# A change to a kernel

A Trainium2 kernel in raw Bass for eight cores. Each change is traced through the code before it is run; then its result is given, and at the end why.

## The inputs

From the reference program:

~~~python
D_MODEL = 2048
BATCH = 8
SEQ = 2048
DEPTH = 2
N_META = 16
MLSTM_W = D_MODEL // 2
CONV_W = D_MODEL - MLSTM_W
MLSTM_HEADS = 4
DV = MLSTM_W // MLSTM_HEADS
DQK = DV // 2
QK_W = MLSTM_HEADS * DQK
CHUNK = 64
CONV_K = 3
D_FF = -(-8 * D_MODEL // (3 * 256)) * 256
GATE_CAP = 15.0
EPS = 1e-6
SPLIT_SIZES = (QK_W, QK_W, MLSTM_W, MLSTM_W, MLSTM_HEADS, MLSTM_HEADS, CONV_W, CONV_W, CONV_W)
D_IN = sum(SPLIT_SIZES)
kernel_name = "hymba_mlstm_shortconv_swiglu"
def setup_inputs(seed: int = 0) -> dict:
    key = jax.random.key(seed)
    ks = jax.random.split(key, 14)
    nrm = lambda k, shape, s: jax.random.normal(k, shape, jnp.float32) * s
    gain = lambda k, shape: 1.0 + 0.02 * jax.random.normal(k, shape, jnp.float32)
    b_i = nrm(ks[4], (DEPTH, MLSTM_HEADS), 0.1)
    b_f = 3.0 + nrm(ks[5], (DEPTH, MLSTM_HEADS), 0.5)
    return {
        "x": nrm(ks[0], (BATCH, SEQ, D_MODEL), 1.0),
        "meta_tokens": nrm(ks[1], (N_META, D_MODEL), 1.0),
        "norm_mix_w": gain(ks[2], (DEPTH, D_MODEL)),
        "w_in": nrm(ks[3], (DEPTH, D_MODEL, D_IN), D_MODEL ** -0.5),
        "b_gates": jnp.concatenate([b_i, b_f], axis=-1),
        "conv_w": nrm(ks[6], (DEPTH, CONV_K, CONV_W), CONV_K ** -0.5),
        "mlstm_norm_w": gain(ks[7], (DEPTH, MLSTM_W)),
        "w_out": nrm(ks[8], (DEPTH, D_MODEL, D_MODEL), D_MODEL ** -0.5),
        "norm_ffn_w": gain(ks[9], (DEPTH, D_MODEL)),
        "w_gate": nrm(ks[10], (DEPTH, D_MODEL, D_FF), D_MODEL ** -0.5),
        "w_up": nrm(ks[11], (DEPTH, D_MODEL, D_FF), D_MODEL ** -0.5),
        "w_down": nrm(ks[12], (DEPTH, D_FF, D_MODEL), D_FF ** -0.5),
        "norm_final_w": gain(ks[13], (D_MODEL,)),
    }
~~~

## The kernel

This version passes the check below.

~~~python
from contextlib import ExitStack
import numpy as np
import concourse.bass as bass
import concourse.mybir as mybir
from concourse.bass_utils import run_bass_kernel_spmd
F32 = mybir.dt.float32
BF16 = mybir.dt.bfloat16
AF = mybir.ActivationFunctionType
ALU = mybir.AluOpType
D = 2048
KC = 16
NH = 4
DQK = 128
DV = 256
DFF = 5632
NX = 1024
NM = 16
T = NX + NM
EPS = 1e-6
GATE_CAP = 15.0
ENGS = ("sync", "scalar", "vector", "gpsimd", "tensor")
C_NMW, C_NFW, C_NFIN, C_MNW, C_CVW, C_BG, NCOLS = 0, 32, 64, 80, 96, 144, 160
FF_BLOCKS = [(0, 15), (15, 15), (30, 14)]
GROUPS = [[(0, 348), (348, 346), (694, 346)], [(0, 512), (512, 512)]]
X_GROUPS = [(NM, 512), (NM + 512, 512)]
SEGS = [0, NM, 348, 512, 528, 694, T]
CHUNKS = [[(0, NM)] + [(NM + 128 * i, 128) for i in range(8)], [(128 * i, 128) for i in range(8)]]
NSLOT = 4
PLANS = [
    [("v", 0), ("qk", 0), ("v", 1), ("qk", 1), ("og", 0), ("conv", 0), ("og", 1), ("qk", 2), ("v", 2), ("og", 2),
     ("conv", 1), ("qk", 3), ("v", 3), ("og", 3), ("conv", 2), ("conv", 3)],
    [("v", 0), ("qk", 0), ("og", 0), ("v", 1), ("qk", 1), ("conv", 0), ("og", 1), ("qk", 2), ("v", 2), ("og", 2),
     ("qk", 3), ("v", 3), ("og", 3), ("conv", 1), ("conv", 2), ("conv", 3)],
]
SLOT_COLS = 256
V0_COLS = SLOT_COLS + 8
class Buf:
    __slots__ = ("name", "w", "rs", "excl")
    def __init__(self, name, excl=False):
        self.name = name
        self.w = None
        self.rs = []
        self.excl = excl
class Op:
    __slots__ = ("eng", "fn", "deps", "dma_key", "signal", "count", "group")
    def __init__(self, eng, fn, dma_key, group):
        self.eng = eng
        self.fn = fn
        self.deps = []
        self.dma_key = dma_key
        self.signal = dma_key is not None
        self.count = None
        self.group = group
class Prog:
    def __init__(self):
        self.ops = {e: [] for e in ENGS}
    def op(self, eng, fn, reads=(), writes=(), dma_key=None, group=None):
        o = Op(eng, fn, dma_key, group)
        deps = {}
        def add(p):
            if p is None:
                return
            if p.eng == "tensor" and eng == "tensor":
                return
            if group is not None and p.group == group:
                return
            deps[id(p)] = p
        for r in reads:
            add(r.w)
            if r.excl:
                for rd in r.rs:
                    if rd.eng != eng:
                        add(rd)
        for w in writes:
            add(w.w)
            for rd in w.rs:
                add(rd)
        for w in writes:
            w.w = o
            w.rs = []
        for r in reads:
            if dma_key is None:
                r.rs = [rd for rd in r.rs if rd.eng != eng or rd.dma_key is not None]
            r.rs.append(o)
        deps.pop(id(o), None)
        o.deps = list(deps.values())
        for p in o.deps:
            p.signal = True
        self.ops[eng].append(o)
        return o
    def dma_keys(self):
        ks = set()
        for e in ENGS:
            for o in self.ops[e]:
                if o.dma_key is not None:
                    ks.add(o.dma_key)
        return sorted(ks)
    def emit(self, sems):
        cnt = {}
        for e in ENGS:
            for o in self.ops[e]:
                if not o.signal:
                    continue
                key = ("dma", o.dma_key) if o.dma_key is not None else ("eng", e)
                cnt[key] = cnt.get(key, 0) + (16 if o.dma_key is not None else 1)
                o.count = (key, cnt[key])
        def run(e):
            def body(engobj):
                seen = {}
                for o in self.ops[e]:
                    need = {}
                    for p in o.deps:
                        k, v = p.count
                        if seen.get(k, 0) >= v:
                            continue
                        if need.get(k, 0) < v:
                            need[k] = v
                    for k, v in need.items():
                        engobj.wait_ge(sems[k], v)
                        seen[k] = v
                    ins = o.fn(engobj)
                    if o.signal:
                        k, v = o.count
                        ins.then_inc(sems[k], 16 if k[0] == "dma" else 1)
            return body
        return {e: run(e) for e in ENGS}
def heads_layout():
    q0, k0, v0, o0, g0, u0, b0, c0 = 0, 512, 1024, 2048, 3072, 3080, 4104, 5128
    def cols_of(base, i, w):
        return np.arange(base + i * w, base + (i + 1) * w)
    def qk(h):
        return np.concatenate([cols_of(q0, h, 128), cols_of(k0, h, 128)])
    def v(h):
        return cols_of(v0, h, 256)
    def og(h):
        return cols_of(o0, h, 256)
    def conv(p):
        a, b = 2 * p, 2 * p + 1
        return [np.concatenate([cols_of(u0, a, 128), cols_of(c0, a, 128)]),
                np.concatenate([cols_of(b0, a, 128), cols_of(u0, b, 128)]),
                np.concatenate([cols_of(c0, b, 128), cols_of(b0, b, 128)])]
    at = {"qk": qk, "v": v, "og": og}
    v0g = np.concatenate([v(0), np.arange(g0, g0 + 8)])
    rest = []
    for kind, i in PLANS[0]:
        if (kind, i) != ("v", 0):
            rest += conv(i) if kind == "conv" else [at[kind](i)]
    return v0g, rest
def build_nc():
    nc = bass.Bass("TRN2", target_bir_lowering=False)
    def din(name, shape):
        return nc.dram_tensor(name, shape, F32, kind="ExternalInput").ap()
    x_d = din("x", [2 * NX, D])
    meta_d = din("meta", [NM, D])
    w_v0_d = din("w_v0", [2, 128, KC * V0_COLS])
    w_in_d = din("w_in", [2, 23, 128, KC * SLOT_COLS])
    w_out_d = din("w_out", [2, 8, 128, KC * SLOT_COLS])
    w_gu_d = din("w_gu", [2, 44, 128, KC * SLOT_COLS])
    w_dn_d = [din(f"w_dn{i}", [2, 8, 128, nb * SLOT_COLS]) for i, (tb, nb) in enumerate(FF_BLOCKS)]
    cols_d = din("cols", [128, NCOLS])
    cst_d = din("cst", [128, 512])
    out_d = nc.dram_tensor("out", [2 * NX, D], F32, kind="ExternalOutput").ap()
    cst_s = [nc.dram_tensor(f"cst_keep{l}", [128, NH * (DV + 1)], F32, kind="Internal").ap() for l in range(2)]
    P = Prog()
    es = ExitStack()
    with es:
        sb = lambda name, shape, dt: es.enter_context(nc.sbuf_tensor(name, shape, dt))
        hT = sb("hT", [128, KC, T], F32)
        hb = sb("hb", [128, KC, T], BF16)
        mx = sb("mx", [128, KC, T], BF16)
        wb = [sb(f"wb{i}", [128, KC * (V0_COLS if i == 0 else SLOT_COLS)], BF16) for i in range(NSLOT)]
        QK_N = 2 * 2 * T
        VT_N = 2 * 9 * (DV + 2)
        qv = sb("qv", [128, QK_N + VT_N], BF16)
        SW = 516
        scr = sb("scr", [128, 3, SW], F32)
        rrow = sb("rrow", [128, T], F32)
        acc = sb("acc", [128, T], F32)
        rcol = sb("rcol", [128, 9], F32)
        ssq = sb("ssq", [128, 9], F32)
        cst = sb("cst_sb", [128, 384], F32)
        cols = sb("cols_sb", [128, NCOLS], F32)
        ident_bf = sb("ident_bf", [128, 128], BF16)
        U_bf = sb("U_bf", [128, 128], BF16)
        eps_col = sb("eps_col", [128, 1], F32)
        one_col = sb("one_col", [128, 1], F32)
        graw = sb("graw", [128, 9, 8], F32)
        gth = sb("gth", [128, 9, 8], F32)
        gli = sb("gli", [128, 9, 4], F32)
        glf = sb("glf", [128, 9, 4], F32)
        gcol = sb("gcol", [128, 9, 4], F32)
        bcol = sb("bcol", [128, 9, 4], F32)
        gres = sb("gres", [128, 9, 4], F32)
        glf3 = sb("glf3", [128, 3, 9, 4], BF16)
        cstate = sb("cstate", [128, NH, DV + 1], F32)
        cbf = sb("cbf", [128, DV + 2], BF16)
        ctail = sb("ctail", [128, 16, 2], F32)
        ebc = sb("ebc", [128, 128], F32)
        tmpm = sb("tmpm", [128, 128], F32)
        atm = sb("atm", [128, 128], F32)
        swt = sb("swt", [128, 128], BF16)
        qtil = sb("qtil", [128, 128], BF16)
        ktil = sb("ktil", [128, 128], BF16)
        hmn = sb("hmn", [128, DV], BF16)
        ep = sb("ep", [128, 8], F32)
        banks = [es.enter_context(nc.psum_tensor(f"bank{i}", [128, 512], F32)) for i in range(8)]
        ident_f = cst[:, 0:128]
        maskneg = cst[:, 128:256]
        ones_f = cst[:, 256:384]
        def grid(name, n, m):
            return [[Buf(f"{name}{i}_{j}") for j in range(m)] for i in range(n)]
        b_hT, b_hb, b_mx = grid("hT", KC, 6), grid("hb", KC, 6), grid("mx", KC, 6)
        b_wb = [Buf(f"wb{i}") for i in range(NSLOT)]
        b_qk, b_vt = [Buf("qk0"), Buf("qk1")], [Buf("vt0"), Buf("vt1")]
        b_scr = [Buf(f"scr{i}") for i in range(3)]
        b_r = [Buf(f"r{g}") for g in range(6)]
        b_acc = [Buf(f"acc{g}") for g in range(6)]
        b_rcol = [Buf(f"rcol{c}") for c in range(9)]
        b_bank = [Buf(f"bank{i}", excl=True) for i in range(8)]
        b_cst, b_cols, b_idb, b_ub, b_eps = Buf("cst"), Buf("cols"), Buf("idb"), Buf("ub"), Buf("eps")
        b_graw, b_gth, b_gli, b_glf, b_gcol, b_bcol, b_gres, b_glf3 = (
            Buf(n) for n in ("graw", "gth", "gli", "glf", "gcol", "bcol", "gres", "glf3"))
        b_cstate = [Buf(f"cst{i}") for i in range(NH)]
        b_keep = [Buf("keep0"), Buf("keep1")]
        b_cbf, b_ctail = Buf("cbf"), [Buf(f"ctail{i}") for i in range(16)]
        b_ebc, b_tmpm, b_atm, b_swt, b_qtil, b_ktil, b_hmn, b_ep = (
            Buf(n) for n in ("ebc", "tmpm", "atm", "swt", "qtil", "ktil", "hmn", "ep"))
        def mm(out, lhsT, rhs, start, stop, reads, writes):
            P.op("tensor", lambda e: e.matmul(out, lhsT=lhsT, rhs=rhs, start=start, stop=stop), reads, writes)
        def tr(out, in_, ident, reads, writes):
            P.op("tensor", lambda e: e.transpose(out, in_, ident), reads, writes)
        def act(out, in_, func, reads, writes, bias=None, scale=None, accum_out=None):
            kw = {}
            if bias is not None:
                kw["bias"] = bias
            if scale is not None:
                kw["scale"] = scale
            if accum_out is not None:
                kw["accum_out"] = accum_out
            P.op("scalar", lambda e: e.activation(out, in_, func, **kw), reads, writes)
        def tt(out, in0, in1, op, reads, writes):
            P.op("vector", lambda e: e.tensor_tensor(out, in0, in1, op), reads, writes)
        def stt(out, in0, scalar, in1, op0, op1, reads, writes):
            P.op("vector", lambda e: e.scalar_tensor_tensor(out, in0, scalar, in1, op0, op1), reads, writes)
        def ts(out, in0, s1, s2, op0, op1, reads, writes):
            if s2 is None:
                P.op("vector", lambda e: e.tensor_scalar(out, in0, s1, None, op0), reads, writes)
            else:
                P.op("vector", lambda e: e.tensor_scalar(out, in0, s1, s2, op0, op1), reads, writes)
        def cp(out, in_, reads, writes, eng="vector"):
            if eng == "scalar":
                act(out, in_, AF.Copy, reads, writes)
            else:
                P.op("vector", lambda e: e.tensor_copy(out, in_), reads, writes)
        def memset(ap, val, writes):
            P.op("vector", lambda e: e.memset(ap, val), (), writes)
        def dma(eng, out, in_, reads, writes, key):
            P.op(eng, lambda e: e.dma_start(out=out, in_=in_), reads, writes, dma_key=key)
        stream = []
        for hf in range(2):
            for l in range(2):
                place, n = {}, 0
                for what in PLANS[0][1:]:
                    place[what] = n
                    n += 3 if what[0] == "conv" else 1
                stream.append((w_v0_d[l], KC * V0_COLS))
                for what in PLANS[l][1:]:
                    for i in range(3 if what[0] == "conv" else 1):
                        stream.append((w_in_d[l, place[what] + i], KC * SLOT_COLS))
                stream += [(w_out_d[l, i], KC * SLOT_COLS) for i in range(8)]
                for bi, (tb, nb) in enumerate(FF_BLOCKS):
                    stream += [(w_gu_d[l, tb + j], KC * SLOT_COLS) for j in range(nb)]
                    stream += [(w_dn_d[bi][l, i], nb * SLOT_COLS) for i in range(8)]
        wst = {"use": 0, "load": 0}
        def wfetch():
            i = wst["load"]
            if i < len(stream):
                s = i % NSLOT
                src, n = stream[i]
                dma("gpsimd", wb[s][:, 0:n], src, (), [b_wb[s]], f"wb{s}")
                wst["load"] = i + 1
        def wuse(width=SLOT_COLS):
            s = wst["use"] % NSLOT
            wst["use"] += 1
            return (lambda k, off, n: wb[s][:, k * width + off:k * width + off + n]), b_wb[s]
        ring = {"i": 0, "set": [0, 1, 2, 3, 4]}
        def next_bank():
            st = ring["set"]
            b = st[ring["i"] % len(st)]
            ring["i"] += 1
            return b
        pend = {"later": [], "steps": None, "credit": 0.0, "rate": 0.0}
        def after(n, fn):
            pend["later"].append([n, fn])
        def run_later(every=False):
            due = []
            for item in pend["later"]:
                item[0] -= 1
                if item[0] <= 0 or every:
                    due.append(item)
            pend["later"] = [i for i in pend["later"] if i not in due]
            for item in due:
                item[1]()
        at = {"og": -1, "qk": -1, "v": -1, "A": -1, "B": -1, "s": 0}
        def step_ready():
            nch, s = len(cur["chunks"]), at["s"]
            if pend["steps"] is None:
                return False
            t0, n = cur["chunks"][(s - 2) % nch]
            ok_c = s < 2 or at["og"] >= len(cur["groups"]) * ((s - 2) // nch) + over(t0, n)[-1]
            ok_b = not 1 <= s <= NH * nch or at["v"] >= (s - 1) // nch
            ok_a = s >= NH * nch or at["qk"] >= s // nch
            return ok_a and ok_b and ok_c
        def run_step():
            if next(pend["steps"], None) is None:
                pend["steps"] = None
            at["s"] += 1
        def steps_until(what, h):
            while at[what] < h:
                assert step_ready()
                run_step()
                pend["credit"] -= 1.0
        def tick(weight=1.0):
            run_later()
            if pend["steps"] is not None:
                pend["credit"] = min(pend["credit"] + pend["rate"] * weight, 3.0)
                while pend["credit"] >= 1.0 and step_ready():
                    pend["credit"] -= 1.0
                    run_step()
        cur = {"hf": 0, "groups": GROUPS[0], "chunks": CHUNKS[0]}
        def segs(t0, n):
            return [i for i in range(len(SEGS) - 1) if t0 < SEGS[i + 1] and SEGS[i] < t0 + n]
        def on(bufs, g):
            return [bufs[i] for i in segs(*cur["groups"][g])]
        def over(t0, n):
            return [g for g, (a, m) in enumerate(cur["groups"]) if t0 < a + m and a < t0 + n]
        def unit(wap, bw, off, src, bsrc, order, g):
            t0, tn = cur["groups"][g]
            b = next_bank()
            for i, k in enumerate(order):
                mm(banks[b][:, 0:tn], wap(k, off, 128), src[:, k, t0:t0 + tn], i == 0, i == len(order) - 1,
                   [bw] + on(bsrc[k], g), [b_bank[b]])
            return b
        ALLK = list(range(KC))
        def norm_row(g):
            t0, tn = cur["groups"][g]
            b = next_bank()
            mm(banks[b][:, 0:tn], ones_f, acc[:, t0:t0 + tn], True, True, [b_cst] + on(b_acc, g), [b_bank[b]])
            act(rrow[:, t0:t0 + tn], banks[b][:, 0:tn], AF.Ln, [b_bank[b], b_eps], on(b_r, g), bias=eps_col[:, 0:1], scale=1.0 / D)
            act(rrow[:, t0:t0 + tn], rrow[:, t0:t0 + tn], AF.Exp, on(b_r, g), on(b_r, g), scale=-0.5)
        def norm_col(g):
            cs = [c for c, (t0, n) in enumerate(cur["chunks"]) if over(t0, n) and over(t0, n)[-1] == g]
            b = next_bank()
            for c in cs:
                t0, n = cur["chunks"][c]
                mm(banks[b][0:n, c:c + 1], acc[:, t0:t0 + n], ones_f[:, 0:1], True, True,
                   [b_cst] + [b_acc[i] for i in segs(t0, n)], [b_bank[b]])
            parts = [[c] for c in cs if cur["chunks"][c][1] < 128] + [[c for c in cs if cur["chunks"][c][1] == 128]]
            for p in parts:
                if not p:
                    continue
                n = cur["chunks"][p[0]][1]
                o, bf = rcol[0:n, p[0]:p[-1] + 1], [b_rcol[c] for c in p]
                act(o, banks[b][0:n, p[0]:p[-1] + 1], AF.Ln, [b_bank[b], b_eps], bf, bias=eps_col[0:n, 0:1], scale=1.0 / D)
                act(o, o, AF.Exp, bf, bf, scale=-0.5)
        def residual(f, g, b, wcol, final):
            t0, tn = cur["groups"][g]
            h = hT[:, f, t0:t0 + tn]
            tt(h, banks[b][:, 0:tn], h, ALU.add, [b_bank[b]], on(b_hT[f], g))
            if wcol is None:
                return
            a = acc[:, t0:t0 + tn]
            if f == 0:
                act(a, h, AF.Square, on(b_hT[f], g), on(b_acc, g))
            else:
                si = (f * len(cur["groups"]) + g) % 3
                sq = scr[:, si, 0:tn]
                act(sq, h, AF.Square, on(b_hT[f], g), [b_scr[si]])
                tt(a, a, sq, ALU.add, [b_scr[si]], on(b_acc, g))
            w = cols[:, wcol + f:wcol + f + 1]
            if final:
                act(h, h, AF.Copy, [b_cols], on(b_hT[f], g), scale=w)
            else:
                act(hb[:, f, t0:t0 + tn], h, AF.Copy, [b_cols] + on(b_hT[f], g), on(b_hb[f], g), scale=w)
        def stage(j):
            return mx[:, 4 * j:4 * j + 4, :].rearrange("p a b -> p (a b)").bitcast(F32), [b for k in range(4 * j, 4 * j + 4) for b in b_mx[k]]
        def qv_stage(j):
            return qv[:, 4096 * j:4096 * (j + 1)].bitcast(F32), b_qk + b_vt
        def fetch_x(hf, c, st, bst, key):
            t0, n = CHUNKS[hf][c]
            if hf == 0 and c == 0:
                src = meta_d[:, :]
            else:
                r0 = hf * NX + 128 * (c - (1 if hf == 0 else 0))
                src = x_d[r0:r0 + 128, :]
            dma("gpsimd" if hf == 0 else "sync", st[0:n, 0:D], src, (), bst, key)
        def load_tile(c, st, bst, wcol):
            t0, n = cur["chunks"][c]
            gs = segs(t0, n)
            junk = scr[:, :, :].rearrange("p a b -> p (a b)").bitcast(BF16)
            act(junk[0:n, 0:D], st[0:n, 0:D], AF.Square, bst, b_scr + [b_rcol[c]], accum_out=ssq[0:n, c:c + 1])
            o = rcol[0:n, c:c + 1]
            act(o, ssq[0:n, c:c + 1], AF.Ln, [b_rcol[c], b_eps], [b_rcol[c]], bias=eps_col[0:n, 0:1], scale=1.0 / D)
            act(o, o, AF.Exp, [b_rcol[c]], [b_rcol[c]], scale=-0.5)
            for kq in range(4):
                b = next_bank()
                for j in range(4):
                    k = 4 * kq + j
                    tr(banks[b][:, n * j:n * j + n], st[0:n, 128 * k:128 * k + 128], ident_f[0:n, 0:n],
                       bst + [b_cst], [b_bank[b]])
                pv = banks[b][:, 0:4 * n].rearrange("p (a b) -> p a b", a=4)
                ks = range(4 * kq, 4 * kq + 4)
                cp(hT[:, 4 * kq:4 * kq + 4, t0:t0 + n], pv, [b_bank[b]], [b_hT[k][g] for k in ks for g in gs],
                   eng="scalar" if kq % 2 else "vector")
                wv = cols[:, wcol + 4 * kq:wcol + 4 * kq + 4].unsqueeze(2).broadcast_to([128, 4, n])
                tt(hb[:, 4 * kq:4 * kq + 4, t0:t0 + n], pv, wv, ALU.mult, [b_bank[b], b_cols],
                   [b_hb[k][g] for k in ks for g in gs])
            if c > 0:
                row_of(c - 1)
        def row_of(c):
            t0, n = cur["chunks"][c]
            gs = segs(t0, n)
            b = next_bank()
            tr(banks[b][:, 0:n], rcol[0:n, c:c + 1].broadcast_to([n, 128]), ident_f[0:n, 0:n], [b_rcol[c], b_cst], [b_bank[b]])
            cp(rrow[:, t0:t0 + n], banks[b][:, 0:n], [b_bank[b]], [b_r[g] for g in gs])
        def store_tile(hf, groups, i, st, bst, key):
            c = i + (1 if hf == 0 else 0)
            t0, n = CHUNKS[hf][c]
            gs = segs(t0, n)
            for kq in range(4):
                b = next_bank()
                for j in range(4):
                    k = 4 * kq + j
                    tr(banks[b][:, 128 * j:128 * j + 128], hT[:, k, t0:t0 + 128], ident_f,
                       [b_hT[k][g] for g in gs] + [b_cst], [b_bank[b]])
                o = st[:, 512 * kq:512 * kq + 512]
                if kq % 2:
                    act(o, banks[b][:, :], AF.Copy, [b_bank[b], b_rcol[c]], bst, scale=rcol[:, c:c + 1])
                else:
                    ts(o, banks[b][:, :], rcol[:, c:c + 1], None, ALU.mult, None, [b_bank[b], b_rcol[c]], bst)
            r0 = hf * NX + 128 * i
            dma("sync", out_d[r0:r0 + 128, :], st[:, 0:D], bst, (), key)
        qk_v = qv[:, 0:QK_N].rearrange("p (h s t) -> p h s t", h=2, s=2)
        vt = qv[:, QK_N:QK_N + VT_N].rearrange("p (h c d) -> p h c d", h=2, c=9)
        def v_unit(h, wap, bw, width, c, l):
            par = h % 2
            steps_until("B", h - 2)
            if c == len(cur["chunks"]) - 1:
                at["v"] = h
            t0, n = cur["chunks"][c]
            gs = segs(t0, n)
            b = next_bank()
            for k in range(KC):
                mm(banks[b][0:n, 0:width], hb[:, k, t0:t0 + n], wap(k, 0, width), k == 0, k == KC - 1,
                   [b_hb[k][g] for g in gs] + [bw], [b_bank[b]])
            act(vt[0:n, par, c, 0:DV], banks[b][0:n, 0:DV], AF.Copy, [b_bank[b], b_rcol[c]], [b_vt[par]],
                scale=rcol[0:n, c:c + 1])
            if width > SLOT_COLS:
                stt(graw[0:n, c, :], banks[b][0:n, DV:DV + 8], rcol[0:n, c:c + 1], cols[0:n, C_BG + 8 * l:C_BG + 8 * l + 8],
                    ALU.mult, ALU.add, [b_bank[b], b_rcol[c], b_cols], [b_graw])
            tick(0.75)
        def qk_units(h, wap, bw, g):
            par = h % 2
            steps_until("A", h - 2)
            if g == len(cur["groups"]) - 1:
                at["qk"] = h
            t0, tn = cur["groups"][g]
            b = unit(wap, bw, 0, hb, b_hb, ALLK, g)
            stt(qk_v[:, par, 0, t0:t0 + tn], banks[b][:, 0:tn], DQK ** -0.5, rrow[:, t0:t0 + tn], ALU.mult, ALU.mult,
                [b_bank[b]] + on(b_r, g), [b_qk[par]])
            tick()
            b = unit(wap, bw, 128, hb, b_hb, ALLK, g)
            tt(qk_v[:, par, 1, t0:t0 + tn], banks[b][:, 0:tn], rrow[:, t0:t0 + tn], ALU.mult, [b_bank[b]] + on(b_r, g), [b_qk[par]])
            tick()
        def og_slot(h):
            wap, bw = wuse()
            for g, (t0, tn) in enumerate(cur["groups"]):
                for j in range(2):
                    b = unit(wap, bw, 128 * j, hb, b_hb, ALLK, g)
                    s = scr[:, 2 - j, 0:tn]
                    tt(s, banks[b][:, 0:tn], rrow[:, t0:t0 + tn], ALU.mult, [b_bank[b]] + on(b_r, g), [b_scr[2 - j]])
                    if j == 1:
                        for jj in range(2):
                            act(mx[:, 2 * h + jj, t0:t0 + tn], scr[:, 2 - jj, 0:tn], AF.Sigmoid, [b_scr[2 - jj]], on(b_mx[2 * h + jj], g))
                        at["og"] = len(cur["groups"]) * h + g
                    tick()
            wfetch()
        def conv_pair(l, hf, p):
            ws = [wuse()]
            for cc in range(2):
                c = 2 * p + cc
                ws.append(wuse())
                at = [(0, 0), (0, 128), (1, 0)] if cc == 0 else [(1, 128), (2, 0), (2, 128)]
                (u_s, u_o), (c_s, c_o), (b_s, b_o) = at
                wc = [cols[:, C_CVW + l * 24 + j * 8 + c:C_CVW + l * 24 + j * 8 + c + 1] for j in range(3)]
                for g, (t0, tn) in enumerate(cur["groups"]):
                    ai = g % 2
                    a, bA = scr[:, ai, :], b_scr[ai]
                    cb, bC = scr[:, 2, 0:tn], b_scr[2]
                    r2, r1 = acc[:, t0:t0 + tn], rrow[:, t0:t0 + tn]
                    b = unit(ws[u_s][0], ws[u_s][1], u_o, hb, b_hb, ALLK, g)
                    if g > 0:
                        pn = cur["groups"][g - 1][1]
                        cp(a[:, 0:2], scr[:, 1 - ai, pn:pn + 2], [b_scr[1 - ai]], [bA])
                    elif hf == 0:
                        memset(a[:, 0:2], 0.0, [bA])
                    else:
                        cp(a[:, 0:2], ctail[:, l * 8 + c, :], [b_ctail[l * 8 + c]], [bA])
                    tt(a[:, 2:2 + tn], banks[b][:, 0:tn], r2, ALU.mult, [b_bank[b]] + on(b_acc, g), [bA])
                    tick()
                    b = unit(ws[c_s][0], ws[c_s][1], c_o, hb, b_hb, ALLK, g)
                    tt(a[:, 2:2 + tn], banks[b][:, 0:tn], a[:, 2:2 + tn], ALU.mult, [b_bank[b]], [bA])
                    tick()
                    b = unit(ws[b_s][0], ws[b_s][1], b_o, hb, b_hb, ALLK, g)
                    ts(cb, a[:, 2:2 + tn], wc[2], None, ALU.mult, None, [bA, b_cols], [bC])
                    stt(cb, a[:, 1:1 + tn], wc[1], cb, ALU.mult, ALU.add, [bA, b_cols], [bC])
                    stt(cb, a[:, 0:tn], wc[0], cb, ALU.mult, ALU.add, [bA, b_cols], [bC])
                    if hf == 0 and g == len(cur["groups"]) - 1:
                        cp(ctail[:, l * 8 + c, :], a[:, tn:tn + 2], [bA], [b_ctail[l * 8 + c]])
                    tt(cb, cb, r1, ALU.mult, on(b_r, g), [bC])
                    tt(mx[:, 8 + c, t0:t0 + tn], banks[b][:, 0:tn], cb, ALU.mult, [b_bank[b], bC], on(b_mx[8 + c], g))
                    tick()
                if cc == 0:
                    wfetch()
            wfetch()
            wfetch()
        def gates_chain():
            act(gth[:, :, :], graw[:, :, :], AF.Tanh, [b_graw], [b_gth], scale=1.0 / GATE_CAP)
            ts(gli[:, :, :], gth[:, :, 0:4], GATE_CAP, None, ALU.mult, None, [b_gth], [b_gli])
            act(glf[:, :, :], gth[:, :, 4:8], AF.Exp, [b_gth], [b_glf], scale=-GATE_CAP)
            act(glf[:, :, :], glf[:, :, :], AF.Ln, [b_glf, b_eps], [b_glf], bias=one_col[:, 0:1])
            ts(glf[:, :, :], glf[:, :, :], -1.0, None, ALU.mult, None, [b_glf], [b_glf])
            ts(glf3[:, 0, :, :], glf[:, :, :], 1.0, None, ALU.mult, None, [b_glf], [b_glf3])
            tt(gres[:, :, :], glf[:, :, :], glf3[:, 0, :, :], ALU.subtract, [b_glf, b_glf3], [b_gres])
            ts(glf3[:, 1, :, :], gres[:, :, :], 1.0, None, ALU.mult, None, [b_gres], [b_glf3])
            tt(gres[:, :, :], gres[:, :, :], glf3[:, 1, :, :], ALU.subtract, [b_glf3], [b_gres])
            ts(glf3[:, 2, :, :], gres[:, :, :], 1.0, None, ALU.mult, None, [b_gres], [b_glf3])
        def gates_sum():
            b = next_bank()
            for c, (t0, n) in enumerate(cur["chunks"]):
                for i3 in range(3):
                    mm(banks[b][0:n, 4 * c:4 * c + 4], U_bf[0:n, 0:n], glf3[0:n, i3, c, :], i3 == 0, i3 == 2,
                       [b_ub, b_glf3], [b_bank[b]])
            nch = len(cur["chunks"])
            c0 = 0
            if cur["chunks"][0][1] < 128:
                n = cur["chunks"][0][1]
                cp(bcol[0:n, 0, :], banks[b][0:n, 0:4], [b_bank[b]], [b_bcol])
                c0 = 1
            cp(bcol[:, c0:nch, :], banks[b][:, 4 * c0:4 * nch].rearrange("p (a b) -> p a b", b=4), [b_bank[b]], [b_bcol])
            tt(gcol[:, 0:nch, :], gli[:, 0:nch, :], bcol[:, 0:nch, :], ALU.subtract, [b_gli, b_bcol], [b_gcol])
        def mlstm_steps(l, hf):
            MBA, MBN, MBC = 5, 6, 7
            bA, bN, bC = b_bank[MBA], b_bank[MBN], b_bank[MBC]
            Bbc_r = banks[MBA][:, 0:128]
            kps_r = banks[MBA][:, 128:192].bitcast(BF16)
            ST_r = banks[MBA][:, 256:384]
            hmT_r = [banks[MBA][:, 384 + 64 * j:448 + 64 * j].bitcast(BF16) for j in range(2)]
            num_r = banks[MBN]
            dC_r = banks[MBC]
            chunks, groups = cur["chunks"], cur["groups"]
            todo = [(h, c) for h in range(NH) for c in range(len(chunks))]
            ns = len(todo)
            if hf > 0:
                cp(cbf[:, 0:DV + 1], cstate[:, 0, :], [b_cstate[0]], [b_cbf], eng="scalar")
            for s in range(ns + 2):
                hasC, hasB, hasA = 0 <= s - 2 < ns, 0 <= s - 1 < ns, s < ns
                if hasB:
                    hB, cB = todo[s - 1]
                    if cB == len(chunks) - 1:
                        at["B"] = hB
                    nB = chunks[cB][1]
                    pB = hB % 2
                    firstB = (hf == 0 and cB == 0)
                    vB = vt[0:nB, pB, cB, 0:DV + 1]
                    if not firstB:
                        mm(num_r[0:nB, 0:DV + 1], qtil[:, 0:nB], cbf[:, 0:DV + 1], True, False, [b_qtil, b_cbf], [bN])
                    mm(num_r[0:nB, 0:DV + 1], swt[0:nB, 0:nB], vB, firstB, True, [b_swt, b_vt[pB]], [bN])
                    mm(dC_r[:, 0:DV + 1], ktil[0:nB, :], vB, True, True, [b_ktil, b_vt[pB]], [bC])
                if hasA:
                    hA, cA = todo[s]
                    if cA == len(chunks) - 1:
                        at["A"] = hA
                    tA, nA = chunks[cA]
                    pA = hA % 2
                    firstA = (hf == 0 and cA == 0)
                    qA, kA = qk_v[:, pA, 0, tA:tA + nA], qk_v[:, pA, 1, tA:tA + nA]
                    tr(Bbc_r[:, 0:nA], bcol[0:nA, cA, hA:hA + 1].broadcast_to([nA, 128]), ident_f[0:nA, 0:nA], [b_bcol, b_cst], [bA])
                    mm(ST_r[0:nA, 0:nA], kA, qA, True, True, [b_qk[pA]], [bA])
                    tr(kps_r[0:nA, :], kA, ident_bf[:, :], [b_qk[pA], b_idb], [bA])
                if hasC:
                    hC, cC = todo[s - 2]
                    tC, nC = chunks[cC]
                    gC = segs(tC, nC)
                    for j in range(2):
                        tr(hmT_r[j][:, 0:nC], hmn[0:nC, 128 * j:128 * j + 128], ident_bf[0:nC, 0:nC], [b_hmn, b_idb], [bA])
                if hasA:
                    stt(tmpm[0:nA, 0:nA], Bbc_r[0:nA, 0:nA], gcol[0:nA, cA, hA:hA + 1], maskneg[0:nA, 0:nA], ALU.add, ALU.add,
                        [bA, b_gcol, b_cst], [b_tmpm])
                if hasB:
                    cst_h = cstate[:, hB, :]
                    if firstB:
                        cp(cst_h, dC_r[:, 0:DV + 1], [bC], [b_cstate[hB]])
                    else:
                        stt(cst_h, cst_h, ebc[:, nB - 1:nB], dC_r[:, 0:DV + 1], ALU.mult, ALU.add, [b_ebc, bC], [b_cstate[hB]])
                if hasA:
                    act(atm[0:nA, 0:nA], tmpm[0:nA, 0:nA], AF.Exp, [b_tmpm], [b_atm])
                    act(ebc[:, 0:nA], Bbc_r[:, 0:nA], AF.Exp, [bA], [b_ebc])
                    tt(swt[0:nA, 0:nA], ST_r[0:nA, 0:nA], atm[0:nA, 0:nA], ALU.mult, [bA, b_atm], [b_swt])
                    ts(ktil[0:nA, :], kps_r[0:nA, :], atm[0:nA, nA - 1:nA], None, ALU.mult, None, [bA, b_atm], [b_ktil])
                if hasB:
                    n = nB
                    act(ep[0:n, 1:2], num_r[0:n, DV:DV + 1], AF.Square, [bN], [b_ep])
                    act(hmn[0:n, :], num_r[0:n, 0:DV], AF.Square, [bN], [b_hmn, b_ep], accum_out=ep[0:n, 0:1])
                    if cB + 1 < len(chunks):
                        cp(cbf[:, 0:DV + 1], cst_h, [b_cstate[hB]], [b_cbf], eng="scalar")
                    elif hf > 0 and hB + 1 < NH:
                        cp(cbf[:, 0:DV + 1], cstate[:, hB + 1, :], [b_cstate[hB + 1]], [b_cbf], eng="scalar")
                if hasC:
                    nw = C_MNW + l * 8 + 2 * hC
                    for j in range(2):
                        o = mx[:, 2 * hC + j, tC:tC + nC]
                        stt(o, hmT_r[j][:, 0:nC], cols[:, nw + j:nw + j + 1], o, ALU.mult, ALU.mult,
                            [bA, b_cols], [b_mx[2 * hC + j][g] for g in gC])
                if hasB:
                    ts(ep[0:n, 2:3], ep[0:n, 1:2], 1.0, EPS, ALU.max, ALU.mult, [b_ep], [b_ep])
                if hasA and not firstA:
                    tt(qtil[:, 0:nA], qA, ebc[:, 0:nA], ALU.mult, [b_qk[pA], b_ebc], [b_qtil])
                if hasB:
                    act(ep[0:n, 4:5], ep[0:n, 0:1], AF.Ln, [b_ep], [b_ep], scale=1.0 / DV, bias=ep[0:n, 2:3])
                    act(ep[0:n, 5:6], ep[0:n, 4:5], AF.Exp, [b_ep], [b_ep], scale=-0.5)
                    act(hmn[0:n, :], num_r[0:n, 0:DV], AF.Copy, [bN, b_ep], [b_hmn], scale=ep[0:n, 5:6])
                yield s
        def square_rows():
            for g, (t0, tn) in enumerate(cur["groups"]):
                r1 = rrow[:, t0:t0 + tn]
                tt(acc[:, t0:t0 + tn], r1, r1, ALU.mult, on(b_r, g), on(b_acc, g))
        def heads_phase(l, hf, loader):
            chunks, groups = cur["chunks"], cur["groups"]
            at.update({"og": -1, "qk": -1, "v": -1, "A": -1, "B": -1, "s": 0})
            n_units = 20 * 2 * len(groups)
            pend["rate"] = (len(chunks) * NH + 2) / (n_units * 0.93)
            if loader is not None:
                v0, qk0, v1, qk1 = wuse(V0_COLS), wuse(), wuse(), wuse()
                nch = len(chunks)
                lag0, lag1 = (1, 3) if hf == 0 else (2, 2)
                done = 0
                for i in range(nch + lag1):
                    if i < nch:
                        loader(i)
                        if i == 1:
                            memset(vt[:, :, :, DV:DV + 1], 1.0, b_vt)
                    if i == nch:
                        row_of(nch - 1)
                    if 0 <= i - lag0 < nch:
                        v_unit(0, v0[0], v0[1], V0_COLS, i - lag0, l)
                    c = i - lag1
                    if c < 0:
                        continue
                    v_unit(1, v1[0], v1[1], SLOT_COLS, c, l)
                    if c == nch - 1:
                        wfetch()
                        gates_chain()
                        after(3, gates_sum)
                    while done < len(groups) and sum(groups[done]) <= sum(chunks[c]):
                        qk_units(0, qk0[0], qk0[1], done)
                        if done == len(groups) - 1:
                            wfetch()
                            wfetch()
                        qk_units(1, qk1[0], qk1[1], done)
                        done += 1
                wfetch()
                run_later(True)
                square_rows()
                ring["set"] = [0, 1, 2, 3, 4]
                pend["steps"] = mlstm_steps(l, hf)
            else:
                memset(vt[:, :, :, DV:DV + 1], 1.0, b_vt)
                w = wuse(V0_COLS)
                for c in range(len(chunks)):
                    v_unit(0, w[0], w[1], V0_COLS, c, l)
                wfetch()
                gates_chain()
                after(3, gates_sum)
                w = wuse()
                for g in range(len(groups)):
                    qk_units(0, w[0], w[1], g)
                wfetch()
                run_later(True)
                square_rows()
                pend["steps"] = mlstm_steps(l, hf)
                pend["rate"] *= 40 / 44.0
            def qk_slot(h):
                w = wuse()
                for g in range(len(groups)):
                    qk_units(h, w[0], w[1], g)
                wfetch()
            def v_slot(h):
                w = wuse()
                for c in range(len(chunks)):
                    v_unit(h, w[0], w[1], SLOT_COLS, c, l)
                wfetch()
            do = {"qk": qk_slot, "v": v_slot, "og": og_slot, "conv": lambda i: conv_pair(l, hf, i)}
            for kind, i in PLANS[l][4 if loader is not None else 2:]:
                do[kind](i)
            while pend["steps"] is not None:
                run_step()
            pend["credit"] = 0.0
        MIXK = list(range(8, KC)) + list(range(8))
        def outproj_phase(l):
            ng = len(cur["groups"])
            for s in range(8):
                wap, bw = wuse()
                for ft in range(2):
                    f = 2 * s + ft
                    for g in range(ng):
                        b = unit(wap, bw, 128 * ft, mx, b_mx, MIXK, g)
                        residual(f, g, b, C_NFW + 16 * l, False)
                        if f == KC - 1:
                            after(2, lambda g=g: norm_row(g))
                        tick()
                wfetch()
        def ffn_phase(l, nxt):
            groups = cur["groups"]
            ng = len(groups)
            wcol, final, finish = nxt
            ring["set"] = list(range(8))
            si = 0
            for bi, (tb, nb) in enumerate(FF_BLOCKS):
                for j in range(nb):
                    wap, bw = wuse()
                    for g, (t0, tn) in enumerate(groups):
                        s, bS = scr[:, si, 0:tn], b_scr[si]
                        si = (si + 1) % 3
                        r1 = rrow[:, t0:t0 + tn]
                        b = unit(wap, bw, 0, hb, b_hb, ALLK, g)
                        tick()
                        tt(s, banks[b][:, 0:tn], r1, ALU.mult, [b_bank[b]] + on(b_r, g), [bS])
                        act(s, s, AF.Silu, [bS], [bS])
                        b = unit(wap, bw, 128, hb, b_hb, ALLK, g)
                        tick()
                        tt(s, banks[b][:, 0:tn], s, ALU.mult, [b_bank[b]], [bS])
                        tt(mx[:, j, t0:t0 + tn], s, r1, ALU.mult, [bS] + on(b_r, g), on(b_mx[j], g))
                    wfetch()
                last = bi == len(FF_BLOCKS) - 1
                for sl in range(8):
                    wap, bw = wuse()
                    for ft in range(2):
                        f = 2 * sl + ft
                        for g in range(ng):
                            b = unit(wap, bw, 128 * ft, mx, b_mx, list(range(nb)), g)
                            residual(f, g, b, wcol if last else None, final)
                            if last and f == KC - 1:
                                after(2, lambda g=g: finish(g))
                            tick()
                    wfetch()
        dma("sync", cst[:, :], cst_d[:, 0:384], (), [b_cst], "c_cst")
        dma("sync", cols[:, :], cols_d[:, :], (), [b_cols], "c_cols")
        for c in range(4):
            st, bst = stage(c)
            fetch_x(0, c, st, bst, f"sg{c}")
            if c in (1, 3):
                wfetch()
        dma("gpsimd", ident_bf[:, :], cst_d[:, 0:128], (), [b_idb], "c_idb")
        dma("gpsimd", U_bf[:, :], cst_d[:, 384:512], (), [b_ub], "c_ub")
        memset(bcol[:, :, :], 0.0, [b_bcol])
        memset(eps_col[:, :], EPS, [b_eps])
        memset(one_col[:, :], 1.0, [b_eps])
        memset(graw[:, :, :], 0.0, [b_graw])
        def both(g):
            norm_row(g)
            norm_col(g)
        for hf in range(2):
            groups0, chunks0 = GROUPS[hf - 1], CHUNKS[hf - 1]
            cur["hf"], cur["groups"], cur["chunks"] = hf, GROUPS[hf], CHUNKS[hf]
            def loader(c, hf=hf):
                if hf == 0:
                    st, bst = stage(c % 4)
                    load_tile(c, st, bst, C_NMW)
                    if c + 4 < len(CHUNKS[0]):
                        fetch_x(0, c + 4, st, bst, f"sg{c % 4}")
                    if c in (3, 4):
                        wfetch()
                    return
                so, bso = stage(2 + c % 2)
                store_tile(0, GROUPS[0], c, so, bso, f"so{c % 2}")
                if c < 2:
                    st, bst = qv_stage(c)
                else:
                    st, bst = stage(c % 2)
                load_tile(c, st, bst, C_NMW)
                if c == 0:
                    for i in (2, 3):
                        st, bst = stage(i % 2)
                        fetch_x(1, i, st, bst, f"st{i % 2}")
                elif c >= 2 and c + 2 < len(CHUNKS[1]):
                    fetch_x(1, c + 2, st, bst, f"st{c % 2}")
            for l in range(2):
                if hf == 1:
                    dma("sync", cstate[:, :, :].rearrange("p a b -> p (a b)"), cst_s[l][:, :], [b_keep[l]], b_cstate, "ckl")
                if l == 0:
                    ring["set"] = list(range(8))
                heads_phase(l, hf, loader if l == 0 else None)
                if hf == 0:
                    dma("sync", cst_s[l][:, :], cstate[:, :, :].rearrange("p a b -> p (a b)"), b_cstate, [b_keep[l]], "cks")
                if hf == 0 and l == 1:
                    for c in range(2):
                        st, bst = qv_stage(c)
                        fetch_x(1, c, st, bst, f"qs{c}")
                if hf == 0 and l == 1:
                    cur["groups"] = X_GROUPS
                outproj_phase(l)
                if l == 0:
                    ffn_phase(l, (C_NMW + 16, False, both))
                else:
                    ffn_phase(l, (C_NFIN, True, norm_col))
                if l == 0:
                    ring["set"] = [0, 1, 2, 3, 4]
            run_later(True)
        for i in range(8):
            so, bso = stage(i % 4)
            store_tile(1, GROUPS[1], i, so, bso, f"se{i % 4}")
        b_fin = [Buf("fin_act"), Buf("fin_dve")]
        act(ep[0:1, 6:7], one_col[0:1, 0:1], AF.Copy, [b_eps], [b_fin[0]])
        memset(ep[0:1, 7:8], 0.0, [b_fin[1]])
        ends = [b for j in range(4) for b in stage(j)[1]]
        P.op("sync", lambda e: None, b_fin + b_wb + b_bank, ends)
        sems = {}
        for e in ENGS:
            sems[("eng", e)] = es.enter_context(nc.semaphore(f"s_{e}"))
        for k in P.dma_keys():
            sems[("dma", k)] = es.enter_context(nc.semaphore(f"d_{k}"))
        bodies = P.emit(sems)
        with nc.Block() as block:
            block.sync(bodies["sync"])
            block.scalar(bodies["scalar"])
            block.vector(bodies["vector"])
            block.gpsimd(bodies["gpsimd"])
            block.tensor(bodies["tensor"])
    return nc
def host_tables(norm_mix_w, norm_ffn_w, norm_final_w, mlstm_norm_w, conv_w, b_gates):
    cols = np.zeros((128, NCOLS), np.float32)
    for l in range(2):
        cols[:, C_NMW + 16 * l:C_NMW + 16 * l + 16] = np.asarray(norm_mix_w[l], np.float32).reshape(16, 128).T
        cols[:, C_NFW + 16 * l:C_NFW + 16 * l + 16] = np.asarray(norm_ffn_w[l], np.float32).reshape(16, 128).T
        cols[:, C_MNW + 8 * l:C_MNW + 8 * l + 8] = np.asarray(mlstm_norm_w[l], np.float32).reshape(8, 128).T
        for j in range(3):
            cols[:, C_CVW + 24 * l + 8 * j:C_CVW + 24 * l + 8 * j + 8] = np.asarray(conv_w[l, j], np.float32).reshape(8, 128).T
        cols[:, C_BG + 8 * l:C_BG + 8 * l + 8] = np.broadcast_to(np.asarray(b_gates[l], np.float32)[None, :], (128, 8))
    cols[:, C_NFIN:C_NFIN + 16] = np.asarray(norm_final_w, np.float32).reshape(16, 128).T
    cst = np.zeros((128, 512), np.float32)
    s = np.arange(128)[:, None]
    t = np.arange(128)[None, :]
    cst[:, 0:128] = np.eye(128, dtype=np.float32)
    cst[:, 128:256] = np.where(s <= t, 0.0, -30000.0).astype(np.float32)
    cst[:, 256:384] = 1.0
    cst[:, 384:512] = (s <= t).astype(np.float32)
    return cols, cst
def slots_of(w, kn):
    n = w.shape[1] // SLOT_COLS
    return np.ascontiguousarray(w.reshape(kn, 128, n, SLOT_COLS).transpose(2, 1, 0, 3).reshape(n, 128, kn * SLOT_COLS))
def weight_layout(w_in, w_out, w_gate, w_up, w_down):
    v0g, rest = heads_layout()
    order = np.concatenate(rest)
    gu = np.stack([np.asarray(w_gate, np.float32).reshape(2, D, 44, 128), np.asarray(w_up, np.float32).reshape(2, D, 44, 128)], axis=3)
    gu = gu.reshape(2, D, 44 * SLOT_COLS)
    w = {
        "w_v0": np.ascontiguousarray(np.stack([w_in[l][:, v0g].reshape(KC, 128, V0_COLS).transpose(1, 0, 2).reshape(128, -1) for l in range(2)])),
        "w_in": np.stack([slots_of(w_in[l][:, order], KC) for l in range(2)]),
        "w_out": np.stack([slots_of(w_out[l], KC) for l in range(2)]),
        "w_gu": np.stack([slots_of(gu[l], KC) for l in range(2)]),
    }
    for i, (tb, nb) in enumerate(FF_BLOCKS):
        w[f"w_dn{i}"] = np.stack([slots_of(w_down[l][128 * tb:128 * (tb + nb)], nb) for l in range(2)])
    return w
_NC_CACHE = {}
def kernel(x, meta_tokens, norm_mix_w, w_in, b_gates, conv_w, mlstm_norm_w, w_out,
           norm_ffn_w, w_gate, w_up, w_down, norm_final_w):
    x = np.asarray(x, np.float32)
    cols, cst = host_tables(np.asarray(norm_mix_w), np.asarray(norm_ffn_w), np.asarray(norm_final_w),
                            np.asarray(mlstm_norm_w), np.asarray(conv_w), np.asarray(b_gates))
    if "nc" not in _NC_CACHE:
        _NC_CACHE["nc"] = build_nc()
    nc = _NC_CACHE["nc"]
    shared = weight_layout(np.asarray(w_in, np.float32), np.asarray(w_out, np.float32), w_gate, w_up,
                           np.asarray(w_down, np.float32))
    shared.update({"meta": np.ascontiguousarray(np.asarray(meta_tokens, np.float32)), "cols": cols, "cst": cst})
    in_maps = [dict(shared, x=np.ascontiguousarray(x[b])) for b in range(8)]
    res = run_bass_kernel_spmd(nc, in_maps, core_ids=list(range(8)))
    return np.stack([np.asarray(r["out"], np.float32) for r in res.results], axis=0)
~~~

## The check

Each version is built for the chip and then run in the instruction-level simulator with its race detector on. The run must end, and the outputs must be finite and agree with the reference within bounds. A version can fail by a data race, a semaphore race, a deadlock, NaN or inf, wrong values, a read of memory that it has not written, or a refusal by the build. The simulator fills memory that was never written with NaN and refuses most reads of bytes that still belong to an earlier tile. The race detector takes semaphore waits and drains, with what follows from them, as order. Queue order serves between TensorE's matmuls and transposes, except in the row-tile case below; on another engine it does not order a compute instruction's write after an earlier compute instruction's read, whatever the distance. It also counts as data races, when nothing orders them, two engines on one PSUM bank and 32-partition quadrant, reads included; two matmuls from different row tiles of one tiling mode into one bank and quadrant; and two Pool instructions in which different Q7 cores both read or both write the same 16 partitions, the cores being counted from each operand's start partition. A wait on an engine's compute instruction covers its earlier compute instructions. Most reads of SBUF or PSUM bytes last written under another tensor's name are refused, padding included.

## Change 1, to the kernel above

~~~diff
--- before.py
+++ after.py
@@ -27,7 +27,7 @@
 CHUNKS = [[(0, NM)] + [(NM + 128 * i, 128) for i in range(8)], [(128 * i, 128) for i in range(8)]]
 NSLOT = 4
 PLANS = [
-    [("v", 0), ("qk", 0), ("v", 1), ("qk", 1), ("og", 0), ("conv", 0), ("og", 1), ("qk", 2), ("v", 2), ("og", 2),
+    [("v", 0), ("v", 1), ("qk", 0), ("qk", 1), ("og", 0), ("conv", 0), ("og", 1), ("qk", 2), ("v", 2), ("og", 2),
      ("conv", 1), ("qk", 3), ("v", 3), ("og", 3), ("conv", 2), ("conv", 3)],
     [("v", 0), ("qk", 0), ("og", 0), ("v", 1), ("qk", 1), ("conv", 0), ("og", 1), ("qk", 2), ("v", 2), ("og", 2),
      ("qk", 3), ("v", 3), ("og", 3), ("conv", 1), ("conv", 2), ("conv", 3)],
@@ -393,7 +393,7 @@
             else:
                 r0 = hf * NX + 128 * (c - (1 if hf == 0 else 0))
                 src = x_d[r0:r0 + 128, :]
-            dma("gpsimd" if hf == 0 else "sync", st[0:n, 0:D], src, (), bst, key)
+            dma("sync", st[0:n, 0:D], src, (), bst, key)
         def load_tile(c, st, bst, wcol):
             t0, n = cur["chunks"][c]
             gs = segs(t0, n)
@@ -641,7 +641,7 @@
             n_units = 20 * 2 * len(groups)
             pend["rate"] = (len(chunks) * NH + 2) / (n_units * 0.93)
             if loader is not None:
-                v0, qk0, v1, qk1 = wuse(V0_COLS), wuse(), wuse(), wuse()
+                v0, v1, qk0, qk1 = wuse(V0_COLS), wuse(), wuse(), wuse()
                 nch = len(chunks)
                 lag0, lag1 = (1, 3) if hf == 0 else (2, 2)
                 done = 0
@@ -660,12 +660,12 @@
                     v_unit(1, v1[0], v1[1], SLOT_COLS, c, l)
                     if c == nch - 1:
                         wfetch()
+                        wfetch()
                         gates_chain()
                         after(3, gates_sum)
                     while done < len(groups) and sum(groups[done]) <= sum(chunks[c]):
                         qk_units(0, qk0[0], qk0[1], done)
                         if done == len(groups) - 1:
-                            wfetch()
                             wfetch()
                         qk_units(1, qk1[0], qk1[1], done)
                         done += 1
@@ -779,7 +779,7 @@
                     load_tile(c, st, bst, C_NMW)
                     if c + 4 < len(CHUNKS[0]):
                         fetch_x(0, c + 4, st, bst, f"sg{c % 4}")
-                    if c in (3, 4):
+                    if c in (4, 5):
                         wfetch()
                     return
                 so, bso = stage(2 + c % 2)
~~~

### Trace

1. The diff, hunk by hunk.
 - `PLANS[0]`: `("v", 1)` moves ahead of `("qk", 0)`. It touches the host column order, `place`, `stream`.
 - `fetch_x`: every x or meta load now issues from `sync`; keys `sg0..sg3` and the `stage(j)` bytes of `mx` are involved.
 - `wuse` unpacking: order v0, v1, qk0, qk1 over slots 0 to 3.
 - Refills in the loader branch: two `wfetch()` after the last `v_unit(1)`, one after the last `qk_units(0)`.
 - `loader`: `wfetch()` at c 4 and 5 instead of 3 and 4.

2. Does the host layout still agree with the device stream? `rest` walks `PLANS[0]` without v0: v1, qk0, qk1, og0, and so on. `place` walks `PLANS[0][1:]` with the same widths (conv 3), so `place[v1]=0`, `place[qk0]=1`, `place[qk1]=2`. Layer 1 looks up by name through the same `place`, while its own order comes from `PLANS[1]`. The `w_in` count is 4+3+4+12 = 23, as declared. Columns follow their names in both layers.

3. Does v0 still land in the wide `wb[0]`? One layer streams 1+23+8+(15+8)+(15+8)+(14+8) = 100 entries, a multiple of 4. Each v0 entry has index 0, 100, 200 or 300, all slot 0. For layer 0 the next slots are v1 in 1, qk0 in 2, qk1 in 3, which is the new unpacking order.

4. Is each slot loaded before its first use in program order in half 0? The prologue calls `wfetch` at c 1 and 3: v0 and v1. `v_unit(0)` begins at i=1 and `v_unit(1)` at i=3, both with their loads recorded. `loader(4)` loads qk0 and `loader(5)` loads qk1. The first `qk_units` needs 348 <= sum(chunks[c]). The sums are 16, 144, 272, 400, so c=3 and i=6. Both loads precede it, and `reads=[bw]` picks up the DMA as `b_wb[s].w`.

5. Are refills recorded only after the last read of their slot? In half 0, nch=9. At c=8 (i=11), `v_unit(0, 8)` ran at i=9 and `v_unit(1, 8)` just ran, so the two `wfetch()` write slots 0 and 1, whose readers are all recorded. Group 2 ends at 1040 and runs at this same c: groups 0 and 1 went at c=3 and c=6 (784 >= 694). After `qk_units(0, ..., 2)` one `wfetch()` refills slot 2; after the loop the last refills slot 3, with qk1 finished. In half 1, both lags are 2; at c=7, `v_unit(0, 7)` precedes `v_unit(1, 7)`, and the groups go at c=3 and c=7. The same order holds.

6. Does the load lead stay at four? Half 0 has 2+2 starting loads, then 2+1+1 refills for four uses; before the change it was 1+2+1. Half 1 calls no loader `wfetch` and inherits four loaded slots. `PLANS[0][4:]` is unchanged, so no use runs ahead of a load.

7. Do the x loads on sync lose an order the gpsimd queue gave? `sg0` serves c=0, 4, 8. The c=4 DMA writes `bst`, whose `w` is the c=0 DMA and whose readers are the transposes and the Square. `add(w.w)` makes sync wait for `sg0>=16` and `add(rd)` for the readers. The Trainium skill (DMA: Bandwidth & Descriptors) says queue position does not order DMAs and only the full increment shows landed data; the explicit waits provide exactly that. Increments for one `sg` key come from one engine, one DMA in flight at a time. The `ident_bf` and `U_bf` loads carry their own `b_idb` and `b_ub`.

8. Is the sync DMA legal, and can it block? Source and destination are both fp32 (the stage is a bitcast), so no cast is asked of the hardware path. There is one contiguous 8 KiB run per partition, far from the descriptor limit. `cst` and `cols` are issued first on sync, before x4, which waits on tile 0's consumers; those need only the earlier loads. All dependencies point backwards in recording order, so no cycle forms.

9. Do the step guards or gates shift? `steps_until("B", -1)` and `steps_until("A", -1)` do nothing at -1. `at["v"]` and `at["qk"]` still reach 1 before `mlstm_steps`. `gates_chain` follows the last v0 unit, which filled `graw`. `gates_sum` is due after three ticks, all from `qk_units`, or at `run_later(True)`. The ones-column memset at i=1 still precedes the first `v_unit` in both halves.

10. Weighing: no fault was met. The riskiest new access is the second refill, into slot 1 right after the last `v_unit(1)`; it closes with `dma("gpsimd", wb[s][:, 0:n], src, (), [b_wb[s]], f"wb{s}")`, whose write entry makes it wait for the tensor reads. The forecast is a pass.

Verdict before the run: it passes the check (chance of passing: 96 in 100).

### Result

The version passed the check. It also gave the right result on a Trainium2 chip.

## Why change 1 passed

A near version read memory that it had not written, or went out of bounds:

~~~text
RuntimeError: Attempt to read data for sbuf tensor wb2 (id: 11) accessed memory that's uninitialized
~~~

From that version to this one:

~~~diff
--- before.py
+++ after.py
@@ -28,5 +28,5 @@
 NSLOT = 4
 PLANS = [
-    [("v", 0), ("qk", 0), ("v", 1), ("qk", 1), ("og", 0), ("conv", 0), ("og", 1), ("qk", 2), ("v", 2), ("og", 2),
+    [("v", 0), ("v", 1), ("qk", 0), ("qk", 1), ("og", 0), ("conv", 0), ("og", 1), ("qk", 2), ("v", 2), ("og", 2),
      ("conv", 1), ("qk", 3), ("v", 3), ("og", 3), ("conv", 2), ("conv", 3)],
     [("v", 0), ("qk", 0), ("og", 0), ("v", 1), ("qk", 1), ("conv", 0), ("og", 1), ("qk", 2), ("v", 2), ("og", 2),
@@ -642,5 +642,5 @@
             pend["rate"] = (len(chunks) * NH + 2) / (n_units * 0.93)
             if loader is not None:
-                v0, qk0, v1, qk1 = wuse(V0_COLS), wuse(), wuse(), wuse()
+                v0, v1, qk0, qk1 = wuse(V0_COLS), wuse(), wuse(), wuse()
                 nch = len(chunks)
                 lag0, lag1 = (1, 3) if hf == 0 else (2, 2)
@@ -661,4 +661,5 @@
                     if c == nch - 1:
                         wfetch()
+                        wfetch()
                         gates_chain()
                         after(3, gates_sum)
@@ -666,5 +667,4 @@
                         qk_units(0, qk0[0], qk0[1], done)
                         if done == len(groups) - 1:
-                            wfetch()
                             wfetch()
                         qk_units(1, qk1[0], qk1[1], done)
~~~

The weakest place is the later refill, `if c in (4, 5):`. The prologue loads only stream entries 0 and 1. In half 0 `lag1` is 3, so `v_unit(1, ...)` first runs at i=3, before `loader(4)` issues entry 2. The weight it reads must therefore be entry 1. `v0, v1, qk0, qk1 = wuse(V0_COLS), wuse(), wuse(), wuse()`, with the matching `PLANS[0]`, puts v1 in `wb1`, fetched in the prologue at c=3. The entries in `wb2` and `wb3` are qk0 and qk1, first used at i=6 (16+3·128=400 ≥ 348), after both loads.

The near version already had the (4, 5) trigger but kept v1 third. Its `v_unit(1)` matmuls at i=3 read `wb2` when no DMA to it had been recorded. `reads` then found `b_wb[2].w` as None, so no wait was emitted. The message names `wb2` as uninitialized; the exact matmul is likely the first one of `v_unit(1)`. The rule comes from the code: for a buffer that is not `excl`, such as a weight slot, `op` makes a read wait only for a write recorded earlier. The kernel before the change also had v1 in slot 2, but `if c in (3, 4):` loaded it in `loader(3)`, which runs before `v_unit` in iteration i=3.

The trace in hindsight. The forecast was right. Step 4 decided it: v0 and v1 come from the prologue, qk0 and qk1 from `loader(4)` and `loader(5)`, and the first `qk_units` falls at i=6. The recounts agree: 100 stream entries per layer, groups at c=3, 6 and 8 in half 0 and at c=3 and 7 in half 1, 8 KiB per partition row. Step 10 ranked the second refill as the riskiest access; the near run shows that the margin lay in v1's first load, which step 4 had already closed. The simulator pass settles the waits on the x loads moved to `sync` for the checker, and the separate chip run gave the right result.

To carry over. When a weight prefetch is issued later in a recorded-dependency kernel, list for each ring slot the iteration that records its first load and the iteration of its first read, because a read recorded before its load gets no wait at all.
